# A change to a kernel

A Trainium2 kernel in Tile. Each change is traced through the code before it is run; then its result is given, and at the end why.

## The inputs

From the reference program:

~~~python
D_MODEL = 1024
BATCH = 1
SEQ = 1024
DEPTH = 1
GDN_HEAD_K = 128
GDN_HEAD_V = 128
GDN_HEADS = D_MODEL // GDN_HEAD_V
GDN_CONV = 4
GDN_CHUNK = 64
GDN_QK_DIM = GDN_HEADS * GDN_HEAD_K
GDN_V_DIM = GDN_HEADS * GDN_HEAD_V
GDN_CONV_DIM = 2 * GDN_QK_DIM + GDN_V_DIM
ATT_HEAD_DIM = 128
ATT_HEADS = D_MODEL // ATT_HEAD_DIM
ATT_KV_HEADS = 2
ATT_Q_DIM = ATT_HEADS * ATT_HEAD_DIM
ATT_KV_DIM = ATT_KV_HEADS * ATT_HEAD_DIM
IDX_HEADS = 8
IDX_DIM = 64
TOPK_MAX = 256
Q_BLOCK = 128
ROPE_THETA = 500000.0
ROPE_FRACTION = 4
D_FF = 4 * D_MODEL
EPS = 1e-6
IN_SPLITS = (GDN_CONV_DIM, GDN_V_DIM, GDN_HEADS, GDN_HEADS,
             ATT_Q_DIM, ATT_KV_DIM, ATT_KV_DIM,
             IDX_HEADS * IDX_DIM, IDX_DIM, IDX_HEADS,
             D_MODEL, D_MODEL)
IN_PROJ_DIM = (GDN_CONV_DIM + GDN_V_DIM + 2 * GDN_HEADS + ATT_Q_DIM + 2 * ATT_KV_DIM
               + IDX_HEADS * IDX_DIM + IDX_DIM + IDX_HEADS + 2 * D_MODEL)
kernel_name = "hybrid_gdn_dsa_gated_merge"
def setup_inputs(seed: int = 0) -> dict:
    key = jax.random.key(seed)
    ks = jax.random.split(key, 14)
    f32 = jnp.float32
    def gain(k, n):
        return 1.0 + 0.02 * jax.random.normal(k, (DEPTH, n), f32)
    x = jax.random.normal(ks[0], (BATCH, SEQ, D_MODEL), f32)
    norm_mix_g = gain(ks[1], D_MODEL)
    w_in = jax.random.normal(ks[2], (DEPTH, D_MODEL, IN_PROJ_DIM), f32) * D_MODEL ** -0.5
    conv_w = jax.random.normal(ks[3], (DEPTH, GDN_CONV, GDN_CONV_DIM), f32) * GDN_CONV ** -0.5
    a_log = jnp.log(jax.random.uniform(ks[4], (DEPTH, GDN_HEADS), f32, 1.0, 16.0))
    dt = jnp.exp(jax.random.uniform(ks[5], (DEPTH, GDN_HEADS), f32, math.log(1e-3), math.log(1e-1)))
    dt_bias = dt + jnp.log(-jnp.expm1(-dt))
    gdn_norm_g = gain(ks[6], GDN_HEAD_V)
    q_norm_g = gain(ks[7], ATT_HEAD_DIM)
    k_norm_g = gain(ks[8], ATT_HEAD_DIM)
    w_out = jax.random.normal(ks[9], (DEPTH, D_MODEL, D_MODEL), f32) * D_MODEL ** -0.5
    norm_mlp_g = gain(ks[10], D_MODEL)
    w_mlp_up = jax.random.normal(ks[11], (DEPTH, D_MODEL, D_FF), f32) * D_MODEL ** -0.5
    w_mlp_down = jax.random.normal(ks[12], (DEPTH, D_FF, D_MODEL), f32) * D_FF ** -0.5
    return {"x": x, "norm_mix_g": norm_mix_g, "w_in": w_in, "conv_w": conv_w,
            "a_log": a_log, "dt_bias": dt_bias, "gdn_norm_g": gdn_norm_g,
            "q_norm_g": q_norm_g, "k_norm_g": k_norm_g, "w_out": w_out,
            "norm_mlp_g": norm_mlp_g, "w_mlp_up": w_mlp_up, "w_mlp_down": w_mlp_down}
def setup_inputs(seed=0):
    import zlib
    import numpy as np
    out = dict(_drawn_inputs(seed))
    spreads = {}
    factors = {'norm_mix_g': 3.883,
     'gdn_norm_g': 8.0,
     'q_norm_g': 8.0,
     'k_norm_g': 8.0,
     'norm_mlp_g': 11.997}
    for name, (base, spread) in spreads.items():
        noise = np.random.default_rng([zlib.crc32(name.encode()), seed]).standard_normal(out[name].shape)
        drawn = base * np.exp(spread * noise) if base else spread * noise
        out[name] = __import__('jax').numpy.asarray(drawn.astype(out[name].dtype))
    for name, factor in factors.items():
        out[name] = (out[name] * factor).astype(out[name].dtype)
    return out
~~~

## The kernel

This version passes the check below. Parts that the changes do not touch are left out, as marked.

~~~python
import math
from contextlib import ExitStack
import numpy as np
import concourse.bass as bass
import concourse.tile as tile
from concourse import mybir
F32 = mybir.dt.float32
F32R = mybir.dt.float32r
BF16 = mybir.dt.bfloat16
F16 = mybir.dt.float16
I32 = mybir.dt.int32
AF = mybir.ActivationFunctionType
OP = mybir.AluOpType
AX = mybir.AxisListType
PSUM = bass.MemoryType.PSUM
DRAM = bass.MemoryType.DRAM
P = 128
S = 1024
D = 1024
NB = S // P
KT = D // P
HALF = 512
H = 8
FF = 4096
EPS = 1e-6
TOPK = 256
NEG = -1.0e30
LOW = -1.0e38
# ... lines 29 to 32 left out
C_GA = 4096
C_GB = 4104
# ... lines 35 to 37 left out
C_IQ = 5648
C_IK = 6160
C_IW = 6224
C_GATEA = 6232
C_GATEB = 7256
def body(tc, a, out, dbg=None):
    nc = tc.nc
    ctx = ExitStack()
    V, A, G, PE, SY = nc.vector, nc.scalar, nc.gpsimd, nc.tensor, nc.sync
    def pool(name, bufs=1, side=None, space=None):
        kw = {}
# ... lines 49 to 52 left out
        if space is not DRAM:
            kw["reuse_waits"] = "tile"
        es = ExitStack()
# ... lines 56 to 60 left out
    w_in = a["w_in"][0]
# ... lines 62 to 71 left out
    ident = cst.tile([P, P], F32, name="ident")
# ... lines 73 to 81 left out
    ht_hi = [[htp.tile([P, HALF], F32R, name=f"hh{k}_{h}") for h in range(2)] for k in range(KT)]
    ht_lo = [[htp.tile([P, HALF], F32R, name=f"hl{k}_{h}") for h in range(2)] for k in range(KT)]
    def rsq(pl, dst, src, n, tag):
        t = pl.tile([P, n], F32, name=tag + "t")
        V.tensor_scalar(dst.bitcast(I32), src.bitcast(I32), -0.5, float(0x5F3759DF), op0=OP.mult, op1=OP.add)
        for _ in range(3):
            V.scalar_tensor_tensor(t, dst, -0.5, src, op0=OP.mult, op1=OP.mult)
            V.tensor_tensor(t, t, dst, op=OP.mult)
            V.scalar_tensor_tensor(dst, t, 1.5, dst, op0=OP.add, op1=OP.mult)
    def split(hi, lo, src, eng=V):
        A.activation(hi, src, AF.Copy)
        eng.tensor_tensor(lo, src, hi.bitcast(F32), op=OP.subtract)
    def wunit(wp, pieces, width, zero=False, rb=2, eng=V):
        raw = wp.tile([P, KT, width], F32, name="wraw", bufs=rb)
        if zero:
            G.memset(raw, 0.0)
        for dst, src, n in pieces:
            SY.dma_start(raw[:, :, dst:dst + n], w_in[:, src:src + n].rearrange("(k p) c -> p k c", p=P))
        hi = wp.tile([P, KT, width], F32R, name="whi")
        lo = wp.tile([P, KT, width], F32R, name="wlo")
        split(hi, lo, raw, eng)
        return hi, lo
    def mm_c(ps, wh, wl, c0, half):
        n = 0
        for k in range(KT):
            h_, l_ = wh[:, k, c0:c0 + P], wl[:, k, c0:c0 + P]
            for l, r in ((h_, ht_hi[k][half]), (h_, ht_lo[k][half]), (l_, ht_hi[k][half])):
                PE.matmul(ps, l, r, start=n == 0, stop=n == 3 * KT - 1)
                n += 1
    def mm_t(ps, wh, wl, tb):
        half, o = tb // 4, (tb % 4) * P
        n = 0
        for k in range(KT):
            h_, l_ = ht_hi[k][half][:, o:o + P], ht_lo[k][half][:, o:o + P]
# ... lines 116 to 118 left out
    def norm_stats(pl, xs, n):
        ss = pl.tile([P, n], F32, name="nss")
        for i, xt in enumerate(xs):
            junk = pl.tile([P, D], F32, name="njunk")
# ... lines 123 to 128 left out
    def norm_transpose(pl, pp, xs, r, gcol, hi, lo, tag):
        ys = []
# ... lines 131 to 142 left out
    wp, wp_es = pool("wp1", bufs=2, side="right")
    n1, n1_es = pool("n1", side="right")
    pd, pd_es = pool("pd", bufs=3, space=PSUM)
# ... lines 146 to 154 left out
    g025 = cst.tile([P, 1], F32, name="g025")
    V.tensor_scalar(g025, vecs[:, 112:113], 0.25, None, op0=OP.mult)
    for half in range(2):
# ... lines 158 to 184 left out
    wh, wl = wunit(wp, [(0, C_GA, 8), (8, C_GB, 8), (16, C_IW, 8), (64, C_IK, 64)], P, zero=True, rb=1, eng=G)
    misc = ix.tile([P, S], F32, name="misc")
    for half in range(2):
        ps = pd.tile([P, HALF], F32, name="dd")
# ... lines 189 to 191 left out
    for half in range(2):
        ps = p1.tile([P, 4, P], F32, name="tp")
# ... lines 194 to 196 left out
    def rope(pl, v, tab, nb, b0, heads, hd, tag, eng=V):
# ... lines 198 to 214 left out
    for nm, src in (("ikh", khh), ("ikl", kll)):
        t = ix.tile([P, S], F32R, name=nm)
        for half in range(2):
# ... lines 218 to 232 left out
    A.activation(gt, gt, AF.Exp, scale=-1.0)
    V.tensor_scalar(gu, gt, 1.0, None, op0=OP.add)
    A.activation(gl_, gu, AF.Ln)
    V.tensor_scalar(gd, gu, -1.0, None, op0=OP.add)
    V.tensor_tensor(gt, gt, gd, op=OP.subtract)
    V.reciprocal(gu, gu)
    V.tensor_tensor(gt, gt, gu, op=OP.mult)
    V.tensor_tensor(gl_, gl_, gt, op=OP.add)
    V.scalar_tensor_tensor(gl_, gx, 0.0, gl_, op0=OP.max, op1=OP.add)
    V.scalar_tensor_tensor(gl_, gl_, -1.0, aexp[:, None, :].to_broadcast([P, NB, H]), op0=OP.mult, op1=OP.mult)
    beta = col("beta")
    A.activation(beta, mt[:, :, 8:16], AF.Exp, scale=-1.0)
    V.tensor_scalar(beta, beta, 1.0, None, op0=OP.add)
# ... lines 246 to 249 left out
    gc, ngc, eg, egl, egd = (col(n) for n in ("gc", "ngc", "eg", "egl", "egd"))
# ... lines 251 to 259 left out
    for u in range(2):
        wh, wl = wunit(wp, [(0, C_IQ + u * 256, 256)], 256, rb=1, eng=G)
        q = ix.tile([P, 6, 4, 64], F32, name="iq")
        for t2 in range(3):
            ps = pd.tile([P, 2, 256], F32, name="dd")
# ... lines 265 to 268 left out
        for qb in range(2, NB):
            n = (qb + 1) * P
            if qb % 2 == 0:
                qs = ix.tile([P, 2, 4, P], F32R, name="iqs", bufs=1)
# ... lines 273 to 278 left out
            qt = ix.tile([P, 4, P], F32R, name="iqt", bufs=2)
# ... lines 280 to 294 left out
            if u == 1:
                G.affine_select(scores[qb][:, n - P:], scores[qb][:, n - P:], pattern=[[-1, P]],
                                compare_op=OP.is_ge, fill=LOW, base=0, channel_multiplier=1)
                dump(f"score{qb}", scores[qb])
    def proj_t(c0):
        wh, wl = wunit(wp, [(0, c0, 256)], 256, rb=1, eng=G)
        t = ix.tile([P, NB, 256], F32, name="pj", bufs=2)
        for t2 in range(4):
            ps = pd.tile([P, 2, 256], F32, name="dd")
# ... lines 304 to 307 left out
    def norm_rope(t, gain):
        v = t.rearrange("p b (h d) -> p b h d", h=2)
        ss = ix.tile([P, NB, 2], F32, name="hss", bufs=2)
        for b in range(NB):
            for hh in range(2):
                junk = ix.tile([P, P], BF16, name="hj")
# ... lines 314 to 338 left out
    def topk():
# ... lines 340 to 343 left out
        chains = [(slice(0, 4), None), (slice(4, 5), 6), (slice(5, 6), 7)]
        V.memset(cand, 0.0)
        for bit in range(31, -1, -1):
            for cs, act in chains:
# ... lines 348 to 350 left out
                if act is None:
                    for qb in range(2, 6):
                        junk = scp.tile([P, S], F16, name="tkeq")
                        V.tensor_scalar(junk[:, :(qb + 1) * P], scores[qb], cand[:, qb - 2:qb - 1], None,
                                        op0=OP.is_ge, op1=OP.add, accum_out=cnt[:, qb - 2:qb - 1])
                    lim, cmp = float(TOPK), OP.is_ge
                else:
                    n = (act + 1) * P
                    junk = scp.tile([P, S], F16, name="tkcm")
                    A.activation(junk[:, :n], scores[act], AF.Sign, scale=-1.0, bias=cand[:, cs],
                                 accum_out=cnt[:, cs])
                    lim, cmp = float(n - 2 * TOPK), OP.is_le
                if bit == 31:
                    V.tensor_scalar(thr[:, cs].bitcast(I32), cnt[:, cs], lim, -1.0, op0=cmp, op1=OP.add)
                else:
                    V.tensor_scalar(tmp[:, cs], cnt[:, cs], lim, float(1 << bit), op0=cmp, op1=OP.mult)
                    V.tensor_tensor(thr[:, cs].bitcast(I32), thr[:, cs].bitcast(I32), tmp[:, cs],
                                    op=OP.bitwise_xor)
            yield
        nxt = scp.tile([P, 2, 2], F32, name="nxt")
        for qb in (6, 7):
            n = (qb + 1) * P
            c = qb - 2
            junk = scp.tile([P, S], F16, name="tkeq")
            V.tensor_scalar(junk[:, :n], scores[qb], thr[:, c:c + 1], None,
                            op0=OP.is_gt, op1=OP.add, accum_out=cnt[:, c:c + 1])
            yield
            for p_, c0 in enumerate((0, HALF)):
                c1 = min(n, c0 + HALF)
                big = scp.tile([P, HALF], F32, name="tkcm")
                V.tensor_scalar(big[:, :c1 - c0], scores[qb][:, c0:c1], thr[:, c:c + 1], BIG,
                                op0=OP.is_le, op1=OP.mult)
                V.tensor_tensor_reduce(out=big[:, :c1 - c0], in0=scores[qb][:, c0:c1], in1=big[:, :c1 - c0],
                                       op0=OP.add, op1=OP.min, scale=1.0, scalar=BIG,
                                       accum_out=nxt[:, p_, c - 4:c - 3])
            yield
        V.tensor_tensor(nxt[:, 0], nxt[:, 0], nxt[:, 1], op=OP.min)
        nxt = nxt[:, 0]
        tm, ti, ni = tmp[:, 4:6], thr[:, 4:6].bitcast(I32), nxt.bitcast(I32)
        V.tensor_scalar(tm, cnt[:, 4:6], float(TOPK), -1.0, op0=OP.is_ge, op1=OP.mult)
        V.tensor_tensor(ni, ni, ti, op=OP.bitwise_xor)
        V.tensor_tensor(ni, ni, tm, op=OP.bitwise_and)
        V.tensor_tensor(ti, ti, ni, op=OP.bitwise_xor)
        need = scp.tile([P, 6], F32, name="need")
        for qb in range(2, NB):
            V.tensor_scalar(junk[:, :(qb + 1) * P], scores[qb], thr[:, qb - 2:qb - 1], None,
                            op0=OP.is_gt, op1=OP.add, accum_out=cnt[:, qb - 2:qb - 1])
        V.tensor_scalar(need, cnt, -1.0, float(TOPK), op0=OP.mult, op1=OP.add)
        for qb in range(2, NB):
            n = (qb + 1) * P
            th = thr[:, qb - 2:qb - 1]
            eq = scp.tile([P, S], F16, name="tkeq")
            cum = scp.tile([P, S], F16, name="tkcm")
            V.tensor_scalar(eq[:, :n], scores[qb], th, None, op0=OP.is_equal)
            V.tensor_tensor_scan(cum[:, :n], eq[:, :n], eq[:, :n], 0.0, op0=OP.add, op1=OP.max)
            V.scalar_tensor_tensor(cum[:, :n], cum[:, :n], need[:, qb - 2:qb - 1], eq[:, :n],
                                   op0=OP.is_le, op1=OP.mult)
            V.scalar_tensor_tensor(eq[:, :n], scores[qb], th, cum[:, :n], op0=OP.is_gt, op1=OP.add)
            V.tensor_scalar(masks[qb], eq[:, :n], -1.0, -NEG, op0=OP.add, op1=OP.mult)
            dump(f"mask{qb}", masks[qb])
            yield
    for qb in range(2):
        if qb:
            G.memset(masks[qb][:, :P], 0.0)
        G.tensor_copy(masks[qb][:, qb * P:], cmask)
    tk = topk()
    def tk_step(n):
        for _ in range(n):
            next(tk, None)
    p1_es.close()
    pd_es.close()
    OG = dr.tile([H, P, S], F32, name="OG")
    ZA = [dr.tile([NB, 4, 32, 32], F32, name=f"ZA{h}") for h in range(H)]
    ZU = [dr.tile([NB * 4, 8, 4, 32], F32, name=f"ZU{h}") for h in range(H)]
    wp, wp_es = pool("wp2", bufs=2, side="right")
    gp, gp_es = pool("gp", side="right")
    pd, pd_es = pool("pd2", bufs=2, space=PSUM)
    pt, pt_es = pool("pt2", bufs=2, space=PSUM)
# ... lines 429 to 650 stand in the diff
        es.close()
    OA = dr.tile([H, P, S], F32, name="OA")
    M1 = dr.tile([H, P, S], F32, name="M1")
    SG = dr.tile([H, P, S], F32, name="SG")
    ka, ka_es = pool("ka", side="right")
    ap, ap_es = pool("ap4", side="right")
    pS, pS_es = pool("pS4", bufs=2, space=PSUM)
    pT, pT_es = pool("pT4", bufs=2, space=PSUM)
    pO, pO_es = pool("pO4", bufs=1, space=PSUM)
    kTh = [ka.tile([P, S], F32R, name=f"kTh{g}") for g in range(2)]
    kTl = [ka.tile([P, S], F32R, name=f"kTl{g}") for g in range(2)]
    vh = ka.tile([P, NB, 256], F32R, name="vh")
    vl = ka.tile([P, NB, 256], F32R, name="vl")
    for half in range(2):
        bs = slice(half * 4, half * 4 + 4)
        t = ap.tile([P, 4, 256], F32, name="gog", bufs=1)
        SY.dma_start(t, KD.rearrange("(b p) c -> p b c", p=P)[:, bs, :])
        for g in range(2):
            ps = pT.tile([P, 4, P], F32, name="pt")
            for i in range(4):
                PE.transpose(ps[:, i, :], t[:, i, g * P:(g + 1) * P], ident)
            hs = slice(half * HALF, (half + 1) * HALF)
            split(kTh[g][:, hs], kTl[g][:, hs], ps.rearrange("p a b -> p (a b)"))
# ... lines 674 to 676 left out
    def attend(qb, g):
        n = (qb + 1) * P
        ql = ap.tile([P, 4, P], F32, name="ql", bufs=2)
        SY.dma_start(ql, QD[qb * P:(qb + 1) * P, g * HALF:(g + 1) * HALF].rearrange("p (h d) -> p h d", h=4))
        ps = pT.tile([P, 4, P], F32, name="pt")
        for i in range(4):
            PE.transpose(ps[:, i, :], ql[:, i, :], ident)
# ... lines 684 to 687 left out
        for i in range(4):
            pi = ap.tile([P, S], F32, name="pr", bufs=5)
            mx = ap.tile([P, 2], F32, name="mx", bufs=4)
            for c, c0 in enumerate(range(0, n, HALF)):
                c1 = min(n, c0 + HALF)
                s_ = pS.tile([P, HALF], F32, name="s")[:, :c1 - c0]
# ... lines 694 to 696 left out
                V.tensor_tensor_reduce(out=pi[:, c0:c1], in0=s_, in1=masks[qb][:, c0:c1], op0=OP.add, op1=OP.max,
                                       scale=P ** -0.5, scalar=LOW, accum_out=mx[:, c:c + 1])
            nm = ap.tile([P, 2], F32, name="nm", bufs=4)
            V.tensor_scalar(nm[:, 0:1], mx[:, 0:1], mx[:, 1:2] if n > HALF else mx[:, 0:1], -1.0,
                            op0=OP.max, op1=OP.mult)
            A.activation(pi[:, :n], pi[:, :n], AF.Exp, bias=nm[:, 0:1], accum_out=nm[:, 1:2])
            V.reciprocal(mx[:, 0:1], nm[:, 1:2])
            V.tensor_scalar(pi[:, :n], pi[:, :n], mx[:, 0:1], None, op0=OP.mult)
            pr.append(pi)
        o_ = pO.tile([P, 4, P], F32, name="o")
        of = o_.rearrange("p a b -> p (a b)")
        for kb in range(qb + 1):
            ps = pT.tile([P, 4, P], F32, name="pt")
            for i in range(4):
                PE.transpose(ps[:, i, :], pr[i][:, kb * P:(kb + 1) * P], ident)
            ph = ap.tile([P, HALF], F32R, name="ph", bufs=2)
            pl = ap.tile([P, HALF], F32R, name="pl", bufs=2)
# ... lines 714 to 719 left out
        A.activation(oa, o_, AF.Copy)
        SY.dma_start(OA[4 * g:4 * g + 4, :, qb * P:(qb + 1) * P].rearrange("h p c -> p h c"), oa)
    def gates(h):
        def tiles(c0):
            wh, wl = wunit(wp, [(0, c0 + h * P, P)], P)
            for half in range(2):
                ps = pd.tile([P, HALF], F32, name="dd")
# ... lines 727 to 731 left out
        og = ap.tile([P, S], F32, name="gog", bufs=1)
        SY.dma_start(og, OG[h])
        for half, hs, ps, th in tiles(C_GZ):
            V.scalar_tensor_tensor(zz[:, hs], th, 1.0, ps, op0=OP.add, op1=OP.mult)
            V.tensor_tensor(zz[:, hs], zz[:, hs], og[:, hs], op=OP.mult)
        for half, hs, ps, th in tiles(C_GATEA):
            V.scalar_tensor_tensor(zz[:, hs], th, 1.0, zz[:, hs], op0=OP.add, op1=OP.mult)
        SY.dma_start(M1[h], zz)
        for half, hs, ps, th in tiles(C_GATEB):
# ... lines 741 to 751 left out
    for es in (pO_es, pT_es, pS_es, pd_es, ap_es, ka_es, wp_es, mk_es, ht_es):
        es.close()
    xp, xp_es = pool("xp", side="left")
# ... lines 755 to 758 left out
    pd, pd_es = pool("pd5", bufs=4, space=PSUM)
    woh, wol = [], []
    for k in range(KT):
        raw = wo.tile([P, D], F32, name="wor", bufs=2)
        SY.dma_start(raw, w_out[k * P:(k + 1) * P, :])
        woh.append(wo.tile([P, D], F32R, name=f"woh{k}"))
        wol.append(wo.tile([P, D], F32R, name=f"wol{k}"))
# ... lines 766 to 768 left out
    def merge_out(tb):
        ts = slice(tb * P, (tb + 1) * P)
        SY.dma_start(x1[tb], x[ts, :])
        tiles = []
        for nm, src in (("mo", OA), ("ms", SG), ("mm", M1)):
# ... lines 774 to 777 left out
        V.tensor_tensor(o_, o_, s_, op=OP.mult)
        V.tensor_tensor(o_, o_, m_, op=OP.add)
# ... lines 780 to 782 left out
        for c in range(2):
            cs = slice(c * HALF, (c + 1) * HALF)
            ps = pd.tile([P, HALF], F32, name="dd")
# ... lines 786 to 790 left out
            V.tensor_tensor(x1[tb][:, cs], x1[tb][:, cs], ps, op=OP.add)
    def norm2(half, tmp, pp):
        for k in range(KT):
            h2h[k, half] = h2p[half].tile([P, HALF], F32R, name=f"h2h{k}_{half}")
            h2l[k, half] = h2p[half].tile([P, HALF], F32R, name=f"h2l{k}_{half}")
        xs = x1[half * 4:half * 4 + 4]
        r = norm_stats(tmp, xs, 4)
        norm_transpose(tmp, pp, xs, r, 104, [h2h[k, half] for k in range(KT)],
                       [h2l[k, half] for k in range(KT)], "tp")
# ... lines 800 to 817 left out
    for fc in range(FF // (FC * P)):
        hid = {}
        for f in range(FC):
            f0 = (fc * FC + f) * P
            raw = mp.tile([P, KT, P], F32, name="ur", bufs=2)
            SY.dma_start(raw, w_up[:, f0:f0 + P].rearrange("(k p) c -> p k c", p=P))
            uh = mp.tile([P, KT, P], F32R, name="uh", bufs=2)
            ul = mp.tile([P, KT, P], F32R, name="ul", bufs=2)
            split(uh, ul, raw)
            for half in range(2):
                ps = pu.tile([P, HALF], F32, name="up")
                n = 0
                for k in range(KT):
                    for l, r in ((uh, h2h), (uh, h2l), (ul, h2h)):
                        PE.matmul(ps, l[:, k, :], r[k, half], start=n == 0, stop=n == 3 * KT - 1)
                        n += 1
                rl = mp.tile([P, HALF], F32, name="rl", bufs=2)
                A.activation(rl, ps, AF.Relu)
                A.activation(rl, rl, AF.Square)
                hh_ = mp.tile([P, HALF], F32R, name="hidh", bufs=10)
                hl_ = mp.tile([P, HALF], F32R, name="hidl", bufs=10)
                split(hh_, hl_, rl)
                hid[f, half] = (hh_, hl_)
        for c in range(2):
            cs = slice(c * HALF, (c + 1) * HALF)
            dw = []
            for f in range(FC):
                f0 = (fc * FC + f) * P
                raw = mp.tile([P, HALF], F32, name="dr", bufs=3)
                SY.dma_start(raw, w_down[f0:f0 + P, cs])
                dh = mp.tile([P, HALF], F32R, name="dh", bufs=6)
                dl = mp.tile([P, HALF], F32R, name="dl", bufs=6)
                split(dh, dl, raw)
                dw.append((dh, dl))
            for tb in range(NB):
                half, o0 = tb // 4, (tb % 4) * P
                ps = pw.tile([P, HALF], F32, name="dn")
                n = 0
                for f in range(FC):
                    hh_, hl_ = (t[:, o0:o0 + P] for t in hid[f, half])
                    dh, dl = dw[f]
                    for l, r in ((hh_, dh), (hh_, dl), (hl_, dh)):
                        PE.matmul(ps, l, r, start=n == 0, stop=n == 3 * FC - 1)
                        n += 1
                V.tensor_tensor(x1[tb][:, cs], x1[tb][:, cs], ps, op=OP.add)
                if fc == FF // (FC * P) - 1:
# ... lines 864 to 869 stand in the diff
    i = np.arange(P)
    c["c_triu"] = (i[:, None] <= i[None, :]).astype(np.float32)
    c["c_mask"] = np.where(i[None, :] <= i[:, None], 0.0, NEG).astype(np.float32)
    fa = [float.fromhex(s) for s in (
        "0x1.0p+0", "0x1.c2ef76p-2", "0x1.8d275ep-3", "0x1.5dc95ap-4", "0x1.341190p-5", "0x1.0f5386p-6",
        "0x1.ddee9cp-8", "0x1.a4ee40p-9", "0x1.72ba44p-10", "0x1.46831ap-11", "0x1.1f91f0p-12",
        "0x1.fa8b84p-14", "0x1.be2188p-15", "0x1.88ec22p-16", "0x1.5a0f4ep-17", "0x1.30c94ep-18")]
    def table(f):
        ang = np.arange(S, dtype=np.float32)[:, None] * np.array(f, np.float32)[None, :]
        cs, sn = np.cos(ang), np.sin(ang)
        t = np.stack([np.concatenate([cs, cs], 1), np.concatenate([-sn, sn], 1)]).astype(np.float32)
        return np.ascontiguousarray(t.reshape(2, NB, P, -1).transpose(2, 0, 1, 3))
    c["c_ropea"] = table(fa)
    c["c_ropei"] = table(fa[::2])
# ... lines 884 to 887 left out
    c["c_xinit"] = xi.reshape(P, 8, 32)
    return c
_INS = ["x", "norm_mix_g", "w_in", "conv_w", "a_log", "dt_bias", "gdn_norm_g", "q_norm_g", "k_norm_g",
        "w_out", "norm_mlp_g", "w_mlp_up", "w_mlp_down"]
def kernel(**inputs):
    import concourse.bacc as bacc
    from concourse.bass_utils import run_bass_kernel_spmd
# ... lines 895 to 897 left out
    host.update(constants())
    for n, v in host.items():
        v = np.ascontiguousarray(v)
        arrays[f"in_{n}_dram"] = v
        aps[n] = nc.dram_tensor(f"in_{n}_dram", v.shape, mybir.dt.from_np(v.dtype), kind="ExternalInput").ap()
    o = nc.dram_tensor("out_0_dram", (1, S, D), F32, kind="ExternalOutput").ap()
# ... lines 904 to 907 left out
~~~

## The check

Each version is built for the chip and then run in the instruction-level simulator with its race detector on. The run must end, and the outputs must be finite and agree with the reference within bounds. A version can fail by a data race, a semaphore race, a deadlock, NaN or inf, wrong values, a read of memory that it has not written, or a refusal by the build. The simulator fills memory that was never written with NaN and refuses most reads of bytes that still belong to an earlier tile. Tile gives a tile its slot at its first write; tiles of one tag take their slots in the order in which the code first writes them, while other ready work may be reordered; a deadlock over slots is found when the kernel is built. The race detector takes semaphore waits and drains, with what follows from them, as order. Queue order serves between TensorE's matmuls and transposes, except in the row-tile case below; on another engine it does not order a compute instruction's write after an earlier compute instruction's read, whatever the distance. It also counts as data races, when nothing orders them, two engines on one PSUM bank and 32-partition quadrant, reads included; two matmuls from different row tiles of one tiling mode into one bank and quadrant; and two Pool instructions in which different Q7 cores both read or both write the same 16 partitions, the cores being counted from each operand's start partition. A wait on an engine's compute instruction covers its earlier compute instructions. Most reads of SBUF or PSUM bytes last written under another tensor's name are refused, padding included.

## Change 1, to the kernel above

~~~diff
--- before.py
+++ after.py
@@ -429,222 +429,373 @@
     pc, pc_es = pool("pc2", bufs=2, space=PSUM)
     po, po_es = pool("po2", bufs=1, space=PSUM)
     pj_, pj_es = pool("pj2", bufs=1, space=PSUM)
+    wv = Weave(tc)
+    V_, A_, G_, PE_, SY_ = (wv.engine(e, n) for e, n in ((V, "V"), (A, "A"), (G, "G"), (PE, "PE"), (SY, "SY")))
     blk = lambda t, b: t[:, b * P:(b + 1) * P]
-    def conv_silu2(ct, name, bufs):
-        wh, wl = wunit(wp, [(0, ct * P, P)], P)
-        u = gp.tile([P, 3 + S], F32, name="cu", bufs=2)
-        G.memset(u[:, 0:3], 0.0)
+    st = [dict() for _ in range(H)]
+    units = [(h, c) for h in range(H) for c in "kqv"]
+    ctile = {"q": 0, "k": 8, "v": 16}
+    raws, whl, cus = {}, {}, {}
+    def load(u):
+        h, c = units[u]
+        ct = ctile[c] + h
+        raws[u] = wp.tile([P, KT, P], F32, name="wraw")
+        SY_.dma_start(raws[u], w_in[:, ct * P:(ct + 1) * P].rearrange("(k p) c -> p k c", p=P))
+    def weights():
+        for u in range(2):
+            load(u)
+        for u in range(len(units)):
+            yield
+            if u > 1:
+                yield ("dense", u - 2)
+            yield "A"
+            hi = wp.tile([P, KT, P], F32R, name="whi")
+            lo = wp.tile([P, KT, P], F32R, name="wlo")
+            A_.activation(hi, raws[u], AF.Copy)
+            yield
+            yield "V"
+            V_.tensor_tensor(lo, raws[u], hi.bitcast(F32), op=OP.subtract)
+            whl[u] = hi, lo
+            yield
+            wv.done("w", u)
+            if u + 2 < len(units):
+                load(u + 2)
+    def dense():
+        for u in range(len(units)):
+            yield ("w", u)
+            if u > 1:
+                yield ("conv", u - 2)
+            hi, lo = whl[u]
+            cu = gp.tile([P, 3 + S], F32, name="cu", bufs=2)
+            cus[u] = cu
+            G_.memset(cu[:, 0:3], 0.0)
+            wv.add(3, conv(u))
+            for half in range(2):
+                ps = pd.tile([P, HALF], F32, name="dd")
+                n = 0
+                for k in range(KT):
+                    h_, l_ = hi[:, k, :], lo[:, k, :]
+                    for l, r in ((h_, ht_hi[k][half]), (h_, ht_lo[k][half]), (l_, ht_hi[k][half])):
+                        PE_.matmul(ps, l, r, start=n == 0, stop=n == 3 * KT - 1)
+                        n += 1
+                        yield 0.0
+                cus[u, half] = ps
+                wv.done("half", (u, half))
+            wv.done("dense", u)
+    def conv(u):
+        h, c = units[u]
+        ct = ctile[c] + h
+        cu = cus[u]
         for half in range(2):
-            ps = pd.tile([P, HALF], F32, name="dd")
-            mm_c(ps, wh, wl, 0, half)
-            A.activation(u[:, 3 + half * HALF:3 + (half + 1) * HALF], ps, AF.Copy)
+            yield ("half", (u, half))
+            yield 0.2
+            A_.activation(cu[:, 3 + half * HALF:3 + (half + 1) * HALF], cus[u, half], AF.Copy)
         cw = [vecs[:, j * 24 + ct:j * 24 + ct + 1] for j in range(4)]
-        o = gp.tile([P, S], F32, name=name, bufs=bufs)
-        A.activation(o, u[:, 0:S], AF.Copy, scale=cw[0])
+        if c == "k" and h > 2:
+            yield ("out", h - 3)
+        if c == "q" and h > 1:
+            yield ("scan", h - 2)
+        yield
+        o = gp.tile([P, S], F32, name={"k": "kt", "q": "qt", "v": "t4"}[c], bufs={"k": 3, "q": 2, "v": 1}[c])
+        A_.activation(o, cu[:, 0:S], AF.Copy, scale=cw[0])
         for j in range(1, 4):
-            V.scalar_tensor_tensor(o, u[:, j:j + S], cw[j], o, op0=OP.mult, op1=OP.add)
-        A.activation(u[:, 0:S], o, AF.Tanh, scale=0.5)
-        V.scalar_tensor_tensor(o, u[:, 0:S], 1.0, o, op0=OP.add, op1=OP.mult)
-        return o
+            yield
+            yield "V"
+            V_.scalar_tensor_tensor(o, cu[:, j:j + S], cw[j], o, op0=OP.mult, op1=OP.add)
+        yield
+        yield "A"
+        A_.activation(cu[:, 0:S], o, AF.Tanh, scale=0.5)
+        yield
+        yield "V"
+        V_.scalar_tensor_tensor(o, cu[:, 0:S], 1.0, o, op0=OP.add, op1=OP.mult)
+        yield
+        wv.done("conv", u)
+        st[h][c + "t"] = o
+        wv.add(2, {"k": keys, "q": queries, "v": values}[c](h))
+    def rsq_w(dst, src, n, tag):
+        t = gp.tile([P, n], F32, name=tag + "t")
+        V_.tensor_scalar(dst.bitcast(I32), src.bitcast(I32), -0.5, float(0x5F3759DF), op0=OP.mult, op1=OP.add)
+        for _ in range(3):
+            yield
+            V_.scalar_tensor_tensor(t, dst, -0.5, src, op0=OP.mult, op1=OP.mult)
+            yield
+            V_.tensor_tensor(t, t, dst, op=OP.mult)
+            yield
+            V_.scalar_tensor_tensor(dst, t, 1.5, dst, op0=OP.add, op1=OP.mult)
     def keys(h):
-        kt = conv_silu2(8 + h, "kt", 3)
+        kt = st[h]["kt"]
         kd = gp.tile([P, NB, P], F32, name="kd", bufs=3)
         es = gp.tile([P, NB, P], F32, name="es", bufs=3)
         am = gp.tile([P, NB, P], F32, name="am", bufs=2)
+        um = gp.tile([P, NB, P], F32, name="um", bufs=3)
         kss = gp.tile([P, NB], F32, name="kss", bufs=2)
-        grams = []
+        if h > 2:
+            yield ("scan", h - 3)
+        if h > 1:
+            yield ("join", h - 2)
         for half in range(2):
             ps = pt.tile([P, 4, P], F32, name="tt")
             for i in range(4):
-                PE.transpose(ps[:, i, :], blk(kt, half * 4 + i), ident)
+                PE_.transpose(ps[:, i, :], blk(kt, half * 4 + i), ident)
+            yield
             for i in range(4):
                 b = half * 4 + i
                 junk = gp.tile([P, P], BF16, name="gj")
-                A.activation(junk, ps[:, i, :], AF.Square, accum_out=kss[:, b:b + 1])
-                A.activation(kd[:, b, :], ps[:, i, :], AF.Copy, scale=egd[:, b, h:h + 1])
+                A_.activation(junk, ps[:, i, :], AF.Square, accum_out=kss[:, b:b + 1])
+                A_.activation(kd[:, b, :], ps[:, i, :], AF.Copy, scale=egd[:, b, h:h + 1])
+                if i % 2:
+                    yield
+        for half in range(2):
             ps = pt.tile([P, 4, P], F32, name="tt")
             for i in range(4):
                 b = half * 4 + i
-                PE.transpose(ps[:, i, :], gc[:, b, h:h + 1].to_broadcast([P, P]), ident)
+                PE_.transpose(ps[:, i, :], gc[:, b, h:h + 1].to_broadcast([P, P]), ident)
+            yield
             hs = slice(half * 4, half * 4 + 4)
             for i in range(4):
                 b = half * 4 + i
-                A.activation(es[:, b, :], ps[:, i, :], AF.Abs, bias=ngc[:, b, h:h + 1])
-            A.activation(es[:, hs, :], es[:, hs, :], AF.Exp, scale=-1.0)
+                A_.activation(es[:, b, :], ps[:, i, :], AF.Abs, bias=ngc[:, b, h:h + 1])
+                if i % 2:
+                    yield
+            A_.activation(es[:, hs, :], es[:, hs, :], AF.Exp, scale=-1.0)
         rk = gp.tile([P, NB], F32, name="rk", bufs=2)
         ke = gp.tile([P, NB], F32, name="ke", bufs=2)
-        V.tensor_scalar(ke, kss, 4 * EPS, None, op0=OP.add)
-        rsq(gp, rk, ke, NB, "rk")
+        V_.tensor_scalar(ke, kss, 4 * EPS, None, op0=OP.add)
+        yield
+        yield from rsq_w(rk, ke, NB, "rk")
         ck = gp.tile([P, NB], F32, name="ck", bufs=2)
         av = gp.tile([P, NB], F32, name="av", bufs=2)
         nb_ = gp.tile([P, NB], F32, name="nb", bufs=2)
-        V.tensor_tensor(av, rk, beta[:, :, h], op=OP.mult)
-        V.tensor_tensor(ck, rk, av, op=OP.mult)
-        V.tensor_scalar(av, av, 0.5, None, op0=OP.mult)
-        V.scalar_tensor_tensor(nb_, ck, -1.0, eg[:, :, h], op0=OP.mult, op1=OP.mult)
+        yield
+        V_.tensor_tensor(av, rk, beta[:, :, h], op=OP.mult)
+        yield
+        V_.tensor_tensor(ck, rk, av, op=OP.mult)
+        V_.tensor_scalar(av, av, 0.5, None, op0=OP.mult)
+        yield
+        V_.scalar_tensor_tensor(nb_, ck, -1.0, eg[:, :, h], op0=OP.mult, op1=OP.mult)
         for half in range(2):
             ps = pt.tile([P, 4, P], F32, name="tt")
             for i in range(4):
                 b = half * 4 + i
-                PE.matmul(ps[:, i, :], blk(kt, b), blk(kt, b), start=True, stop=True)
+                PE_.matmul(ps[:, i, :], blk(kt, b), blk(kt, b), start=True, stop=True)
+            yield
             for i in range(4):
                 b = half * 4 + i
-                V.scalar_tensor_tensor(am[:, b, :], ps[:, i, :], ck[:, b:b + 1], es[:, b, :],
-                                       op0=OP.mult, op1=OP.mult)
+                V_.scalar_tensor_tensor(am[:, b, :], ps[:, i, :], ck[:, b:b + 1], es[:, b, :],
+                                        op0=OP.mult, op1=OP.mult)
+                if i % 2:
+                    yield
         for half in range(2):
             hs = slice(half * 4, half * 4 + 4)
-            G.affine_select(es[:, hs, :], es[:, hs, :], pattern=[[0, 4], [1, P]], compare_op=OP.is_ge,
-                            fill=0.0, base=0, channel_multiplier=-1)
+            G_.affine_select(es[:, hs, :], es[:, hs, :], pattern=[[0, 4], [1, P]], compare_op=OP.is_ge,
+                             fill=0.0, base=0, channel_multiplier=-1)
+        yield
+        st[h].update(kd=kd, aq=es, am=am, av=av, nb=nb_, um=um)
+        wv.done("keys", h)
         for q in range(4):
-            SY.dma_start(ZA[h][:, q].rearrange("n r c -> r n c"),
-                         am[32 * q:32 * q + 32, :, 32 * q:32 * q + 32])
-        um = gp.tile([P, NB, P], F32, name="um", bufs=3)
+            SY_.dma_start(ZA[h][:, q].rearrange("n r c -> r n c"),
+                          am[32 * q:32 * q + 32, :, 32 * q:32 * q + 32])
+        yield
         sa = um.rearrange("p n c -> p (n c)").rearrange("p (r c) -> p r c", r=32)
         for r in range(4):
-            SY.dma_start(sa[32 * r:32 * r + 32], ZA[h].rearrange("n q r c -> (n q) r c"))
+            SY_.dma_start(sa[32 * r:32 * r + 32], ZA[h].rearrange("n q r c -> (n q) r c"))
         sx = gp.tile([P, 8, 32], F32, name="sx", bufs=1)
         stmp = gp.tile([P, 8, 32], F32, name="stmp", bufs=1)
-        SY.dma_start(sx, a["c_xinit"])
+        if h:
+            yield ("zu", h - 1)
+        SY_.dma_start(sx, a["c_xinit"])
+        yield
         for j in range(31):
             w, m = j // 4 + 1, 31 - j
-            G.tensor_tensor(stmp[:, :w, :m], sx[:, :w, j:j + 1].to_broadcast([P, w, m]),
-                            sa[:, j + 1:, j][:, None, :].to_broadcast([P, w, m]), op=OP.mult)
-            G.tensor_tensor(sx[:, :w, j + 1:], sx[:, :w, j + 1:], stmp[:, :w, :m], op=OP.subtract)
+            G_.tensor_tensor(stmp[:, :w, :m], sx[:, :w, j:j + 1].to_broadcast([P, w, m]),
+                             sa[:, j + 1:, j][:, None, :].to_broadcast([P, w, m]), op=OP.mult)
+            G_.tensor_tensor(sx[:, :w, j + 1:], sx[:, :w, j + 1:], stmp[:, :w, :m], op=OP.subtract)
+            yield
         for r in range(4):
-            SY.dma_start(ZU[h][:, :, r, :], sx[32 * r:32 * r + 32])
-        return dict(kt=kt, kd=kd, aq=es, am=am, av=av, nb=nb_, sx=sx, um=um)
-    def join(h, st):
-        am = st["am"]
-        um = st["um"]
-        G.memset(um, 0.0)
+            SY_.dma_start(ZU[h][:, :, r, :], sx[32 * r:32 * r + 32])
+        G_.memset(um, 0.0)
+        yield
+        wv.done("zu", h)
         zu = ZU[h].rearrange("(n q) k r c -> q (k r) n c", q=4)
         for q in range(4):
-            SY.dma_start(um[32 * q:32 * q + 32, :, 32 * q:32 * q + 32], zu[q])
+            SY_.dma_start(um[32 * q:32 * q + 32, :, 32 * q:32 * q + 32], zu[q])
+        yield
+        wv.add(1, join(h))
+    def join(h):
+        if h:
+            yield ("join", h - 1)
+        am, um = st[h]["am"], st[h]["um"]
         t64 = gp.tile([96, NB, 64], F32, name="t64", bufs=1)
-        V.memset(t64[0:32, :, 32:64], 0.0)
+        V_.memset(t64[0:32, :, 32:64], 0.0)
         for q, o in ((0, 0), (1, 32), (2, 0)):
-            V.transpose(t64[32 * q:32 * q + 32, :, o:o + 32], um[32 * q:32 * q + 32, :, 32 * q:32 * q + 32])
+            V_.transpose(t64[32 * q:32 * q + 32, :, o:o + 32], um[32 * q:32 * q + 32, :, 32 * q:32 * q + 32])
+        yield
         ys = gp.tile([P, NB, 32], F32, name="ys", bufs=1)
         yp = pj_.tile([P, NB, 32], F32, name="jj")
         for p_ in range(2):
             lo_, hi_ = slice(64 * p_, 64 * p_ + 32), slice(64 * p_ + 32, 64 * p_ + 64)
             for b in range(NB):
-                PE.matmul(yp[lo_, b, :], am[hi_, b, lo_], um[hi_, b, hi_], start=True, stop=True,
-                          tile_position=(64 * p_ + 32, 64 * p_))
+                PE_.matmul(yp[lo_, b, :], am[hi_, b, lo_], um[hi_, b, hi_], start=True, stop=True,
+                           tile_position=(64 * p_ + 32, 64 * p_))
+        yield
         for p_ in range(2):
             lo_ = slice(64 * p_, 64 * p_ + 32)
-            A.activation(ys[lo_], yp[lo_], AF.Copy)
+            A_.activation(ys[lo_], yp[lo_], AF.Copy)
+        yield
         xp = pj_.tile([P, NB, 32], F32, name="jj")
         for p_ in range(2):
             lo_ = slice(64 * p_, 64 * p_ + 32)
             for b in range(NB):
-                PE.matmul(xp[lo_, b, :], t64[lo_, b, 0:32], ys[lo_, b, :], start=True, stop=True,
-                          tile_position=(64 * p_, 64 * p_))
+                PE_.matmul(xp[lo_, b, :], t64[lo_, b, 0:32], ys[lo_, b, :], start=True, stop=True,
+                           tile_position=(64 * p_, 64 * p_))
         for b in range(NB):
-            PE.matmul(xp[32:64, b, :], ys[0:32, b, :], t64[0:32, b, 0:32], start=True, stop=True,
-                      tile_position=(0, 32))
+            PE_.matmul(xp[32:64, b, :], ys[0:32, b, :], t64[0:32, b, 0:32], start=True, stop=True,
+                       tile_position=(0, 32))
+        yield
         for p_ in range(2):
             lo_, hi_ = slice(64 * p_, 64 * p_ + 32), slice(64 * p_ + 32, 64 * p_ + 64)
-            A.activation(um[lo_, :, hi_], xp[lo_], AF.Copy, scale=-1.0)
-        A.activation(t64[32:64, :, 0:32], xp[32:64], AF.Copy, scale=-1.0)
+            A_.activation(um[lo_, :, hi_], xp[lo_], AF.Copy, scale=-1.0)
+        A_.activation(t64[32:64, :, 0:32], xp[32:64], AF.Copy, scale=-1.0)
+        yield
         y6 = gp.tile([64, NB, 64], F32, name="y6", bufs=1)
         yp = pj_.tile([P, NB, 64], F32, name="jj")
         for b in range(NB):
-            PE.matmul(yp[0:64, b, :], am[64:128, b, 0:64], um[64:128, b, 64:128], start=True, stop=True,
-                      tile_position=(64, 0))
-        A.activation(y6, yp[0:64], AF.Copy)
+            PE_.matmul(yp[0:64, b, :], am[64:128, b, 0:64], um[64:128, b, 64:128], start=True, stop=True,
+                       tile_position=(64, 0))
+        yield
+        A_.activation(y6, yp[0:64], AF.Copy)
+        yield
         xp = pj_.tile([P, NB, 64], F32, name="jj")
         for b in range(NB):
-            PE.matmul(xp[0:64, b, :], t64[0:64, b, :], y6[:, b, :], start=True, stop=True, tile_position=(0, 0))
-        A.activation(um[0:64, :, 64:128], xp[0:64], AF.Copy, scale=-1.0)
-    def queries_values(h, st):
-        kt, aq, av = st["kt"], st["aq"], st["av"]
-        qt = conv_silu2(h, "qt", 2)
+            PE_.matmul(xp[0:64, b, :], t64[0:64, b, :], y6[:, b, :], start=True, stop=True, tile_position=(0, 0))
+        yield
+        A_.activation(um[0:64, :, 64:128], xp[0:64], AF.Copy, scale=-1.0)
+        yield
+        wv.done("join", h)
+        wv.add(0, scan(h))
+    def queries(h):
+        qt = st[h]["qt"]
+        yield ("keys", h)
+        kt, aq = st[h]["kt"], st[h]["aq"]
         qss = gp.tile([P, NB], F32, name="qss", bufs=2)
         for half in range(2):
             hs = slice(half * 4, half * 4 + 4)
             ps = pt.tile([P, 4, P], F32, name="tt")
             for i in range(4):
-                PE.transpose(ps[:, i, :], blk(qt, half * 4 + i), ident)
+                PE_.transpose(ps[:, i, :], blk(qt, half * 4 + i), ident)
+            yield
             for i in range(4):
                 b = half * 4 + i
                 junk = gp.tile([P, P], BF16, name="gj")
-                A.activation(junk, ps[:, i, :], AF.Square, accum_out=qss[:, b:b + 1])
+                A_.activation(junk, ps[:, i, :], AF.Square, accum_out=qss[:, b:b + 1])
+                if i % 2:
+                    yield
             ps = pt.tile([P, 4, P], F32, name="tt")
             for i in range(4):
                 b = half * 4 + i
-                PE.matmul(ps[:, i, :], blk(kt, b), blk(qt, b), start=True, stop=True)
-            V.tensor_tensor(aq[:, hs, :], ps, aq[:, hs, :], op=OP.mult)
-        vt = conv_silu2(16 + h, "t4", 1)
+                PE_.matmul(ps[:, i, :], blk(kt, b), blk(qt, b), start=True, stop=True)
+            yield
+            V_.tensor_tensor(aq[:, hs, :], ps, aq[:, hs, :], op=OP.mult)
+            yield
+        st[h]["qss"] = qss
+        wv.done("queries", h)
+    def values(h):
+        vt = st[h]["vt"]
+        yield ("keys", h)
+        if h > 1:
+            yield ("out", h - 2)
+        av = st[h]["av"]
         vv = gp.tile([P, NB, P], F32, name="vv", bufs=2)
         for half in range(2):
             ps = pt.tile([P, 4, P], F32, name="tt")
             for i in range(4):
-                PE.transpose(ps[:, i, :], blk(vt, half * 4 + i), ident)
+                PE_.transpose(ps[:, i, :], blk(vt, half * 4 + i), ident)
+            yield
             for i in range(4):
                 b = half * 4 + i
-                A.activation(vv[:, b, :], ps[:, i, :], AF.Copy, scale=av[:, b:b + 1])
-        st.update(qt=qt, qss=qss, vv=vv)
-    def scan(h, d):
-        kt, kd, aq, vv, qt, um, nb_, qss = (d[k] for k in ("kt", "kd", "aq", "vv", "qt", "um", "nb", "qss"))
+                A_.activation(vv[:, b, :], ps[:, i, :], AF.Copy, scale=av[:, b:b + 1])
+                if i % 2:
+                    yield
+        st[h]["vv"] = vv
+        wv.done("values", h)
+    def scan(h):
+        yield ("queries", h)
+        yield ("values", h)
+        if h:
+            yield ("scan", h - 1)
+        d = st[h]
+        kt, kd, aq, vv, qt, um, nb_ = (d[k] for k in ("kt", "kd", "aq", "vv", "qt", "um", "nb"))
         oo = vv
         oss = gp.tile([P, NB], F32, name="oss", bufs=2)
-        st = None
+        d["oss"] = oss
+        sta = None
         for b in range(NB):
             p_o = po.tile([P, 2, P], F32, name="oo")
             if b:
                 p_ks = pc.tile([P, P], F32, name="cc")
-                PE.matmul(p_ks, blk(kt, b), st, start=True, stop=True)
-                PE.matmul(p_o[:, 0, :], blk(qt, b), st, start=True, stop=True)
+                PE_.matmul(p_ks, blk(kt, b), sta, start=True, stop=True)
+                PE_.matmul(p_o[:, 0, :], blk(qt, b), sta, start=True, stop=True)
+                yield
                 r = gp.tile([P, P], F32, name="sr", bufs=1)
-                V.scalar_tensor_tensor(r, p_ks, nb_[:, b:b + 1], vv[:, b, :], op0=OP.mult, op1=OP.add)
+                V_.scalar_tensor_tensor(r, p_ks, nb_[:, b:b + 1], vv[:, b, :], op0=OP.mult, op1=OP.add)
                 qs = gp.tile([P, P], F32, name="sqs", bufs=1)
-                A.activation(qs, p_o[:, 0, :], AF.Copy, scale=eg[:, b, h:h + 1])
+                A_.activation(qs, p_o[:, 0, :], AF.Copy, scale=eg[:, b, h:h + 1])
+                yield
             else:
                 r = vv[:, b, :]
             p_v = pc.tile([P, P], F32, name="cc")
-            PE.matmul(p_v, um[:, b, :], r, start=True, stop=True)
+            PE_.matmul(p_v, um[:, b, :], r, start=True, stop=True)
+            yield
             vn = gp.tile([P, P], F32, name="svn", bufs=2)
-            A.activation(vn, p_v, AF.Copy)
+            A_.activation(vn, p_v, AF.Copy)
+            yield
             if b < NB - 1:
                 p_s = pc.tile([P, P], F32, name="cc")
-                PE.matmul(p_s, kd[:, b, :], vn, start=True, stop=True)
+                PE_.matmul(p_s, kd[:, b, :], vn, start=True, stop=True)
+            PE_.matmul(p_o[:, 1, :], aq[:, b, :], vn, start=True, stop=True)
+            yield
+            if b < NB - 1:
                 sn = gp.tile([P, P], F32, name="sst", bufs=2)
                 if b:
-                    V.scalar_tensor_tensor(sn, st, egl[:, b, h:h + 1], p_s, op0=OP.mult, op1=OP.add)
+                    V_.scalar_tensor_tensor(sn, sta, egl[:, b, h:h + 1], p_s, op0=OP.mult, op1=OP.add)
                 else:
-                    V.tensor_copy(sn, p_s)
-                st = sn
-            PE.matmul(p_o[:, 1, :], aq[:, b, :], vn, start=True, stop=True)
+                    V_.tensor_copy(sn, p_s)
+                sta = sn
             if b:
-                V.tensor_tensor(oo[:, b, :], p_o[:, 1, :], qs, op=OP.add)
+                V_.tensor_tensor(oo[:, b, :], p_o[:, 1, :], qs, op=OP.add)
             else:
-                V.tensor_copy(oo[:, b, :], p_o[:, 1, :])
+                V_.tensor_copy(oo[:, b, :], p_o[:, 1, :])
+            yield
             junk = gp.tile([P, P], BF16, name="gj")
-            A.activation(junk, oo[:, b, :], AF.Square, accum_out=oss[:, b:b + 1])
+            A_.activation(junk, oo[:, b, :], AF.Square, accum_out=oss[:, b:b + 1])
+        wv.done("scan", h)
+        wv.add(4, output(h))
+    def output(h):
+        yield 0.5
+        oss, qss, oo, og = (st[h][k] for k in ("oss", "qss", "vv", "kt"))
         fo = gp.tile([P, NB], F32, name="fo", bufs=2)
         fe = gp.tile([P, NB], F32, name="fe", bufs=2)
-        V.tensor_scalar(fe, qss, 4 * EPS, 128 * EPS, op0=OP.add, op1=OP.mult)
-        V.scalar_tensor_tensor(fe, oss, 1.0 / P, fe, op0=OP.mult, op1=OP.add)
-        rsq(gp, fo, fe, NB, "fo")
-        for b in range(NB):
-            V.tensor_scalar(oo[:, b, :], oo[:, b, :], fo[:, b:b + 1], None, op0=OP.mult)
-        og = kt
+        V_.tensor_scalar(fe, qss, 4 * EPS, 128 * EPS, op0=OP.add, op1=OP.mult)
+        yield
+        V_.scalar_tensor_tensor(fe, oss, 1.0 / P, fe, op0=OP.mult, op1=OP.add)
+        yield
+        yield from rsq_w(fo, fe, NB, "fo")
+        yield
+        V_.tensor_tensor(oo, oo, fo[:, :, None].to_broadcast([P, NB, P]), op=OP.mult)
+        yield
         for half in range(2):
-            ps = pc.tile([P, 4, P], F32, name="cc")
-            for i in range(4):
-                PE.transpose(ps[:, i, :], oo[:, half * 4 + i, :], ident)
-            A.activation(og[:, half * HALF:(half + 1) * HALF], ps.rearrange("p a b -> p (a b)"), AF.Copy, scale=g025)
-        SY.dma_start(OG[h], og)
-    states = []
-    for i in range(H + 2):
-        if i > 1:
-            scan(i - 2, states[i - 2])
-        if i < H:
-            states.append(keys(i))
-        if 0 < i <= H:
-            join(i - 1, states[i - 1])
-            queries_values(i - 1, states[i - 1])
+            ps = pt.tile([P, 4, P], F32, name="tt")
+            for i in range(4):
+                PE_.transpose(ps[:, i, :], oo[:, half * 4 + i, :], ident)
+            yield
+            A_.activation(og[:, half * HALF:(half + 1) * HALF], ps.rearrange("p a b -> p (a b)"), AF.Copy, scale=g025)
+            yield
+        SY_.dma_start(OG[h], og)
+        yield
+        wv.done("out", h)
+    wv.add(1, weights())
+    wv.add(9, dense())
+    wv.run()
     tk_step(100)
     sc_es.close()
     for es in (pj_es, po_es, pc_es, pt_es, gp_es):
@@ -864,6 +1015,86 @@
                     SY.dma_start(out[tb * P:(tb + 1) * P, cs], x1[tb][:, cs])
     for es in (pw_es, pu_es, mp_es, h2b_es, h2a_es, xp_es, dr_es, cst_es):
         es.close()
+class Weave:
+    def __init__(self, tc):
+        self.tc, self.now, self.idle, self.t = tc, 0.0, 0.0, 0.0
+        self.busy, self.last, self.ev, self.chains = {}, {}, {}, []
+    def engine(self, eng, name):
+        return _Ordered(self, eng, name)
+    def add(self, prio, gen):
+        self.chains.append([prio, len(self.chains), gen, self.now, None, self.now])
+    def done(self, *key):
+        self.ev[key] = self.now
+    def issue(self, name, ins, dur, lat):
+        prev = self.last.get(name)
+        if prev is not None:
+            self.tc.add_manual_dep(ins.ins, prev, mybir.DependencyInfo(
+                mybir.DependencyClass.NoSync, mybir.DependencyReason.DATA), reason="order")
+        self.last[name] = ins.ins.name
+        end = max(self.busy.get(name, 0.0), self.now) + dur
+        self.busy[name] = end
+        if name == "PE":
+            self.now = end
+        self.t = max(self.t, end + lat)
+        return ins
+    def run(self):
+        while self.chains:
+            best, soon = None, None
+            for c in self.chains:
+                if isinstance(c[4], tuple):
+                    if c[4] not in self.ev:
+                        continue
+                    c[3] = max(c[3], self.ev[c[4]])
+                    c[4] = None
+                elif c[4] is not None:
+                    c[3] = max(c[3], self.busy.get(c[4], 0.0))
+                    c[4] = None
+                if c[3] <= self.now + 1e-6:
+                    if best is None or c[:2] < best[:2]:
+                        best = c
+                elif soon is None or c[3] < soon:
+                    soon = c[3]
+            if best is None:
+                assert soon is not None, [c[4] for c in self.chains]
+                self.idle += soon - self.now
+                self.now = soon
+                continue
+            self.t = self.now
+            y = next(best[2], "end")
+            if y == "end":
+                self.chains = [c for c in self.chains if c is not best]
+            elif y is None:
+                best[3] = self.t
+            elif isinstance(y, float):
+                best[3] = max(self.now + y, self.now)
+            else:
+                best[3] = self.now
+                best[4] = y
+class _Ordered:
+    def __init__(self, wv, eng, name):
+        self.wv, self.eng, self.name = wv, eng, name
+    def __getattr__(self, op):
+        f = getattr(self.eng, op)
+        name, wv = self.name, self.wv
+        def call(*args, **kw):
+            ins = f(*args, **kw)
+            o = args[0] if args else kw["out"]
+            n = 1
+            for d in o.shape[1:]:
+                n *= d
+            if name == "PE":
+                fast = op == "matmul" and args[1].dtype == F32R
+                if op == "matmul" and "tile_position" in kw:
+                    return wv.issue(name, ins, 0.03, 0.25)
+                return wv.issue(name, ins, (n * (0.417 if fast else 0.835) + 2.5) / 1e3, 0.25)
+            if name == "SY":
+                return wv.issue(name, ins, 0.5, 3.5)
+            if name == "A":
+                return wv.issue(name, ins, 0.13 + n / 1200 + (0.1 if "accum_out" in kw else 0), 0.15)
+            if name == "V":
+                return wv.issue(name, ins, 0.07 + n / 960, 0.12)
+            return wv.issue(name, ins, 0.1 + n * (2.2 if op == "tensor_tensor" else 1.0) / 1200, 0.15)
+        return call
 def constants():
     c = {}
     c["c_ident"] = np.eye(P, dtype=np.float32)
~~~

### Trace

1. The hunks in order.
 - Pool block: `Weave` and wrappers `V_, A_, G_, PE_, SY_` are made. `conv_silu2` becomes the function `load` and generators `weights/dense/conv` (tags `wraw`, `whi`, `wlo`, `cu`, `dd`, `kt`, `qt`, `t4`).
 - `rsq_w` replaces `rsq` here (tags `rkt`, `fot`).
 - `keys` becomes a generator (tags `kd`, `es`, `um`, 3 slots; `am`, `kss`, `rk`, `ke`, `ck`, `av`, `nb`, 2 slots; `sx`, `stmp`, 1; PSUM `tt`, 2).
 - `join`, `queries`, `values`, `scan`, `output` become generators; `output` moves its transposes from `cc` to `tt` and scales `oo` by one broadcast multiply.
 - The `for i in range(H + 2)` driver becomes `wv.run()`.
 - Second hunk: classes `Weave` and `_Ordered`; `issue` ties each instruction to the previous one of its engine by `add_manual_dep`.

2. What the manual edges mean. `self.tc.add_manual_dep(ins.ins, prev, ...)` fixes each engine's order to emission order. If a tag's new tile is first written, in emission order, after every access to the tile whose slot it takes, emission order itself is a legal serial order and no slot cycle exists. If not, a cycle is possible, because the scheduler can no longer move the old reader forward past the new writer on one engine. So each tag is checked for that property.

3. Weight tags. `wraw`: `load(u + 2)` follows both readers of `raws[u]`. `whi`/`wlo`: `yield ("dense", u - 2)` precedes the write, and `wv.done("dense", u)` follows the 48 matmuls. Closed. `cu`: `yield ("conv", u - 2)` precedes the memset. Closed.

4. `dd`, two slots: does dense(u) half 0 overwrite conv(u-1)'s half 0 before its copy? That copy is due 0.2 µs after its half, at priority 3. Dense is priority 9 and spends 24 x 0.216 = 5.2 µs on the next half. The copy is emitted first. Closed by `yield 0.2` and `wv.add(3, conv(u))`.

5. Three-slot tags. `kt` waits for `("out", h - 3)`; `kd`, `es`, `um` wait for `("scan", h - 3)`, and scan is their last reader. `am` waits for `("join", h - 2)`, its last reader. `qt` waits for `("scan", h - 2)`, and `vv` for `("out", h - 2)`. `sx`/`stmp` wait for `("zu", h - 1)`. All closed. `t4` has one slot and no event of its own, but dense(v,h) needs conv(k,h), which needs out(h-3), the last thing values(h-1) waits on besides keys(h-1); some 18 µs of model time then pass. Likely safe, by time only.

6. Scan's own tags. `oo`, one slot: `p_o` is read by `V_.tensor_tensor(oo[:, b, :], ...)` before the next block's `p_o`. `cc`, two slots: `p_ks`, `p_v` and `p_s` are each read before the third is written. `jj`, one slot: each of the four tiles is evacuated before the next. Scans and joins are serial by `("scan", h - 1)` and `("join", h - 1)`. Closed.

7. `tt`, two slots, is shared by keys, queries, values and output. Three chains holding one tile each could close a cycle through ACT and PE, since a pair of readers is emitted only after the earlier pair's modelled end. queries(h) and values(h) wait for `("keys", h)`, so three at once needs neighbouring heads to coincide. Open, possible.

8. `nb`, two slots. The writer is in keys(h): `V_.scalar_tensor_tensor(nb_, ck, -1.0, eg[:, :, h], ...)`. The reader is in scan: `V_.scalar_tensor_tensor(r, p_ks, nb_[:, b:b + 1], vv[:, b, :], ...)` for b = 1..7. Head 2 reuses head 0's slot, so the write must follow scan(0)'s block 7. The waits in keys(2) are `if h > 2: yield ("scan", h - 3)` (skipped) and `yield ("join", 0)`. Neither covers scan(0). Scan(0) is only added by `wv.add(0, scan(h))` at the end of join(0). The removed driver ran `scan(i - 2, ...)` before `keys(i)`, which gave that order; only conv(q,h) now has `("scan", h - 2)`, and keys(h) does not come through it.

9. Does the model's clock save it? With 0 at the first dense matmul: dense takes 10.4 µs a unit. conv(k0) ends near 19 to 20 (copy, scale, three V steps of 1.26, tanh, one V step). keys(0) reaches `nb` about 16 to 19 µs later, near 36 to 38. Grams and affine selects bring about 40. Two DMA rounds of roughly 5.5 to 6 bring about 52. The 31 Pool trips cost 11.9 of work plus 31 x 0.15, and each resumes only after the current dense matmul, so 17 to 20: about 71. Two more DMA rounds bring about 82. Join has nine short steps, with ACT shared: about 90 to 93.
 Six units plus the interleaved PE work put dense(k2) at about 70 to 82; conv(k2) ends near 92. keys(2) thus starts at about the time scan(0) starts, within a few microseconds.

10. The race from there. keys(2) needs the two transpose halves, two `es` halves, ten `rsq_w` steps and four small operations: 16 to 20 µs before `nb`. Scan(0) needs block 0 (about 1.8) and six full blocks of `0.47 + 0.39 + 0.36 + 0.39 + 0.47 + 0.53` = 2.6 µs, before matmul granularity and ACT/V queueing make it 3.2 to 3.7, then half a block: 18 at the least, about 22 to 25 with contention. The new `nb` write therefore more likely comes out before scan(0)'s last read. Priority 0 for scan only decides ties between ready chains; it does not shorten its latency chain.

11. Consequence. Both instructions are on V. Emitted first, nb(2)'s write is fixed ahead of scan(0)'s read by the manual edges. The write needs the slot that nb(0) holds until that read. Each waits on the other, and renaming cannot help with two slots held by heads 0 and 1. The build would find a slot deadlock. In later heads the period grows to about 43 µs with scan, join and output on PE, so keys(h) comes later relative to scan(h-2) and the margin is wider.

12. Remaining places. `av` has two slots and is read by values(h-2), emitted well before by several units. `qss` of head h-2 is read by output(h-2) 0.5 µs after scan(h-2), while queries(h) comes after conv(q,h), several µs later. `oss` is read early in output, long before scan(h+2). The `oo` multiply takes two SBUF inputs from partition 0, legal for VectorE. On a VectorE read-after-write the Trainium skill says a semaphore is needed, because DRAIN is not a visibility fence; Tile tracks those, and whether a NoSync edge could displace such a dependence is not visible in the printed lines. `um`, read as `sa`, has all 128 partitions written by four DMAs, then is cleared by `G_.memset(um, 0.0)` before join reads it. No NaN source appears. Event waits form no loop: scan(h-2) depends only on work of head h-2 and earlier heads.

13. Weighing. The unguarded `nb` reuse is the leading fault and falls at build time; it is decided by a fixed modelled schedule that the hand sums place slightly on the failing side, not certainly. The `tt` sharing is a second route to the same failure. Nothing found points at wrong values or unwritten reads. The forecast is a slot deadlock, with a real chance that scan(0) gets ahead and the version passes.

Verdict before the run: it deadlocks (chance of passing: 40 in 100).

### Result

The version deadlocked.

~~~text
DeadlockException: Deadlock detected!
Tile nb_4316 (needed by I-4326, InstTensorScalarPtr from kernel.py::1080) is waiting for a slot of tag 'nb' (without tag= or offset=, a tile's tag is its name) of pool 'gp' (bufs=2); all of that tag's slots are held by nb_3347, nb_3765.
If the tiles on a line above must be live at the same time, raise bufs= for their tag or give some of them another tag.
  line 1135, in kernel: with tile.TileContext(nc) as tc:
~~~

## Trying a fix

Step 8 names this fault: nb_4316 is keys(2)'s tile, while nb_3347 and nb_3765 of heads 0 and 1 hold `bufs=2`. A third slot meets the existing `("scan", h - 3)` wait. `av` and `qss` likewise rest on time alone; three slots give both event cover.

~~~diff
--- before.py
+++ after.py
@@ -565,6 +565,6 @@
         yield from rsq_w(rk, ke, NB, "rk")
         ck = gp.tile([P, NB], F32, name="ck", bufs=2)
-        av = gp.tile([P, NB], F32, name="av", bufs=2)
-        nb_ = gp.tile([P, NB], F32, name="nb", bufs=2)
+        av = gp.tile([P, NB], F32, name="av", bufs=3)
+        nb_ = gp.tile([P, NB], F32, name="nb", bufs=3)
         yield
         V_.tensor_tensor(av, rk, beta[:, :, h], op=OP.mult)
@@ -678,5 +678,5 @@
         yield ("keys", h)
         kt, aq = st[h]["kt"], st[h]["aq"]
-        qss = gp.tile([P, NB], F32, name="qss", bufs=2)
+        qss = gp.tile([P, NB], F32, name="qss", bufs=3)
         for half in range(2):
             hs = slice(half * 4, half * 4 + 4)
~~~

With three slots, `nb` and `av` of head h replace those of head h-3, whose scan keys(h) awaits; `qss` is covered by `("out", h - 3)` through conv(k, h) and keys(h). The modelled emission order does not change. Each extra slot holds 32 bytes per partition before padding, a small space risk. The shared two-slot `tt` could still deadlock later, and races hidden by the build failure may show, so passing is likely but not sure. Chance of passing: 68 in 100.

The patched version passed the check.

The run confirms that the three edits together pass; which are needed was not run, nor was the patched version run on a chip. The patch cures the fault for the check and gives up no overlap, only slot space. The cause's "`nb_4316` is keys(2)'s tile" and "heads 0 and 1" are likely: the message names no heads. `t4` still rests on time and could get a wait for `("values", h - 1)`.

## Why change 1 failed

A tag's tiles share `bufs` slots, and the engine order is forced: `issue` chains each instruction to its predecessor with `add_manual_dep`. A read placed behind the write that waits for its slot can never free it. The rule comes from the code and the message. The old driver ran `scan(i - 2, ...)` before `keys(i)`, which protected the two slots.

On a chip. The build stops while the instructions are being ordered, so no program exists and nothing reaches a chip.

The trace in hindsight. The forecast was right. Steps 8 to 11 decided it: the unguarded `nb` write, the scan read, the VectorE chain. The microsecond sums of steps 9 and 10 were hand estimates; the result settles their sign for some head, not their size.

Step 5 leaves `t4` safe "by time only", and step 12 leaves `av` and `qss` to time. The patched version gives those two a third slot, so whether either would have locked with two is not run. Step 2 says that each tag is checked, but no step checks `rkt` and `fot`, which `rsq_w` makes without `bufs=`. With the one slot that the header of `pool` gives by default, they too rest on time: no event puts the last read of head h-1 before the first write of head h.

`Weave` does not look at `bufs`, so the patched version emits in the same order as the failing one. It passed with `tt` at two slots and `t4` at one: the cycle that step 7 held possible does not close in that order, though no event rules it out if the modelled durations change.

To carry over. When a loop order is replaced by event-driven generators with a forced per-engine order, check for each tag that the last access to the tile whose slot is reused is emitted before the first write of the new tile. A modelled time can give that order, as it does for `t4`; an awaited event keeps it whatever the modelled durations.
